# A change to a kernel

A Trainium2 kernel in raw Bass. Each change is traced through the code before it is run; then its result is given, and at the end why.

## The inputs

From the reference program:

~~~python
D_MODEL = 1024
BATCH = 1
SEQ = 512
DEPTH = 2
GRID_W = 64
CTX_LEN = 256
N_MIXERS = 2
N_RET_LAYERS = (DEPTH + 1) // 2
N_CONV_LAYERS = DEPTH // 2
RET_HEADS = 4
RET_QK_DIM = D_MODEL // RET_HEADS
RET_V_DIM = 2 * RET_QK_DIM
RET_QK_TOTAL = RET_HEADS * RET_QK_DIM
RET_V_TOTAL = RET_HEADS * RET_V_DIM
RET_IN_DIM = 2 * RET_QK_TOTAL + 2 * RET_V_TOTAL
RET_CHUNK = 128
ROPE_AXES = (64, 96, 96)
ROPE_THETA = 10000.0
CONV_WIDTH = 31
N_EXPERTS = 64
TOP_K = 8
N_GROUPS = 8
TOPK_GROUPS = 4
EXPERT_DIM = 256
SHARED_DIM = 256
ROUTE_SCALE = 2.5
MOE_BLOCK = 128
NORM_EPS = 1e-6
LN_EPS = 1e-5
kernel_name = 'hybrid_retention_conformer_moe_dit'
_drawn_inputs = setup_inputs
def setup_inputs(seed: int = 0) -> dict:
    key = jax.random.key(seed)
    ks = jax.random.split(key, 32)
    def nrm(k, shape, scale):
        return jax.random.normal(k, shape, jnp.float32) * scale
    D = D_MODEL
    p = 1.0 - 2.0 ** (-5.0 - np.arange(RET_HEADS))
    decay_base = jnp.asarray(np.log(p / (1.0 - p)), jnp.float32)
    return {
        'x': nrm(ks[0], (BATCH, SEQ, D), 1.0),
        'c': nrm(ks[1], (BATCH, D), 1.0),
        'ctx': nrm(ks[2], (BATCH, CTX_LEN, D), 1.0),
        'c_ctx': nrm(ks[3], (D,), 1.0),
        'mod_w': nrm(ks[4], (DEPTH, D, 6 * D), 0.5 * D ** -0.5),
        'mod_b': nrm(ks[5], (DEPTH, 6 * D), 0.02),
        'norms': 1.0 + nrm(ks[6], (DEPTH, 4, D), 0.05),
        'ret_w_in': nrm(ks[7], (N_RET_LAYERS, D, RET_IN_DIM), D ** -0.5),
        'ret_w_out': nrm(ks[8], (N_RET_LAYERS, RET_V_TOTAL, D), RET_V_TOTAL ** -0.5),
        'ret_decay': decay_base[None, None, :] + nrm(ks[9], (N_RET_LAYERS, 2, RET_HEADS), 0.1),
        'conv_w1': nrm(ks[10], (N_CONV_LAYERS, D, 2 * D), D ** -0.5),
        'conv_b1': nrm(ks[11], (N_CONV_LAYERS, 2 * D), 0.02),
        'conv_dw': nrm(ks[12], (N_CONV_LAYERS, CONV_WIDTH, D), CONV_WIDTH ** -0.5),
        'conv_b_dw': nrm(ks[13], (N_CONV_LAYERS, D), 0.02),
        'conv_ln_g': 1.0 + nrm(ks[14], (N_CONV_LAYERS, D), 0.05),
        'conv_ln_b': nrm(ks[15], (N_CONV_LAYERS, D), 0.02),
        'conv_w2': nrm(ks[16], (N_CONV_LAYERS, D, D), D ** -0.5),
        'conv_b2': nrm(ks[17], (N_CONV_LAYERS, D), 0.02),
        'moe_router': nrm(ks[18], (DEPTH, D, N_EXPERTS), D ** -0.5),
        'moe_bias': nrm(ks[19], (DEPTH, N_EXPERTS), 0.01),
        'moe_w1': nrm(ks[20], (DEPTH, N_EXPERTS, D, EXPERT_DIM), D ** -0.5),
        'moe_w3': nrm(ks[21], (DEPTH, N_EXPERTS, D, EXPERT_DIM), D ** -0.5),
        'moe_w2': nrm(ks[22], (DEPTH, N_EXPERTS, EXPERT_DIM, D), EXPERT_DIM ** -0.5),
        'shared_w1': nrm(ks[23], (DEPTH, D, SHARED_DIM), D ** -0.5),
        'shared_w3': nrm(ks[24], (DEPTH, D, SHARED_DIM), D ** -0.5),
        'shared_w2': nrm(ks[25], (DEPTH, SHARED_DIM, D), SHARED_DIM ** -0.5),
    }
def setup_inputs(seed=0):
    import zlib
    import numpy as np
    out = dict(_drawn_inputs(seed))
    spreads = {}
    factors = {'conv_b1': 3.302, 'conv_ln_b': 3.652, 'conv_b2': 2.819}
    for name, (base, spread) in spreads.items():
        noise = np.random.default_rng([zlib.crc32(name.encode()), seed]).standard_normal(out[name].shape)
        drawn = base * np.exp(spread * noise) if base else spread * noise
        out[name] = __import__('jax').numpy.asarray(drawn.astype(out[name].dtype))
    for name, factor in factors.items():
        out[name] = (out[name] * factor).astype(out[name].dtype)
    return out
~~~

## The kernel

This version passes the check below. Parts that the changes do not touch are left out, as marked.

~~~python
from contextlib import ExitStack
import numpy as np
import concourse.bass as bass
from concourse import mybir
ALU = mybir.AluOpType
ACT = mybir.ActivationFunctionType
AX = mybir.AxisListType
F32 = mybir.dt.float32
I32 = mybir.dt.int32
ds = bass.ds
P = 128
D = 1024
KT = D // P
SEQ = 512
CTX = 256
NT = SEQ // P
# ... lines 17 to 21 left out
MODW = 6 * D
TAPS = 31
HALO = TAPS // 2
NE = 64
TOPK = 8
NG = 8
PER = NE // NG
F = 256
FT = F // P
ROUTE_SCALE = 2.5
BLOCKS = 98
# ... lines 33 to 37 left out
C_ID = 0
C_TRI = C_ID + P
C_TRII = C_TRI + P
C_ONE = C_TRII + P
# ... lines 42 to 47 left out
C_EPS = C_THR + NT
# ... lines 49 to 51 left out
MOD_PARTS = [(0, 0, 3, 1, (None, 0, 1)), (0, 3, 3, 1, (None, 2, 3)), (1, 0, 2, 1, (None, 0)), (1, 2, 4, 2, (1, None, 2, 3))]
DB = D // P
# ... lines 54 to 78 left out
    for part, (_, _, _, scale, _) in enumerate(MOD_PARTS):
# ... lines 80 to 82 left out
    def __init__(self, eng, sem):
        self.eng, self.sem, self.n = eng, sem, 0
# ... lines 85 to 88 left out
    def then(self, ins):
        self.eng.wait_ge(self.sem, self.done(ins))
# ... lines 91 to 97 left out
def build(nc, x, c, ctx, c_ctx, mod_w, mod_b, norms, ret_w_in, ret_w_out, ret_decay,
# ... lines 99 to 101 left out
    with ExitStack() as stack:
# ... lines 103 to 108 left out
        u_rows = [nc.dram_tensor(f"u_rows{i}", [SEQ, D], F32, kind="Internal").ap() for i in range(2)]
# ... lines 110 to 112 left out
        modb = sb("modb", MODW)[:, :].rearrange("p (r d) -> p r d", r=6)
        uT = sb("uT", KT * SEQ)[:, :].rearrange("p (t n) -> p t n", t=KT)
        ring_all = sb("ring", 4 * KT * W)
        ring = [ring_all[:, s * KT * W:(s + 1) * KT * W] for s in range(4)]
        col = sb("col", 160)
        arena_cols = 18700
        arena = sb("arena", arena_cols)
        ps = stack.enter_context(nc.psum_tensor("ps", [P, 8, W], F32))
        ident = cst[:, C_ID:C_ID + P]
# ... lines 122 to 124 left out
        eps_norm = cst[:, C_EPS:C_EPS + 1]
        eps_ln = cst[:, C_EPS + 1:C_EPS + 2]
        ss = col[:, 0:8]
        sd = col[:, 8:16]
        rs = col[:, 16:24]
        dec = col[:, 24:32]
# ... lines 131 to 136 stand in the diff
            assert off + n <= arena_cols
            return arena[:, off:off + n]
        yT = view(0, 8192).rearrange("p (c n) -> p c n", c=4 * HEADS)
        ctx_x = view(0, 2048).rearrange("p (j d) -> p j d", j=2)
        cmod = view(2048, 2048).rearrange("p (r d) -> p r d", r=2)
        uTc = view(8192, 2048).rearrange("p (t n) -> p t n", t=KT)
# ... lines 143 to 149 left out
        ubuf = view(14848, 2048).rearrange("p (s d) -> p s d", s=2)
        junk = view(16896, 1024)
# ... lines 152 to 156 left out
            def __init__(self, at, blocks, conds, products):
                self.bias, self.norm = view(at, P)[0:blocks], view(at + P, P)[0:blocks]
                self.rows = view(at + 2 * P, conds * P).rearrange("p (r n) -> p r n", r=conds)[0:blocks]
                self.blocks, self.conds, self.products = blocks, conds, products[0:conds, 0:blocks * P]
# ... lines 161 to 163 left out
        zin = view(0, KT * (SEQ + 2 * HALO)).rearrange("p (c n) -> p c n", c=KT)
        cacc = view(4352, 4096).rearrange("p (c n) -> p c n", c=KT)
        sgate = view(8448, 1024).rearrange("p (s n) -> p s n", s=2)
        chp = view(9472, 8 * 36).rearrange("p (c k) -> p c k", c=KT)
        chrow = view(9760, 1024)
        b2row = view(10784, 1024)
        mu = view(11808, 512)
        lrs = view(12320, 512)
        lsq = view(12832, 1024).rearrange("p (s n) -> p s n", s=2)
# ... lines 173 to 178 stand in the diff
        oh_b = view(2048, 4 * TOPK * BLOCKS).rearrange("p (s k w b) -> p s k w b", s=2, k=TOPK, w=2)
        yb = view(4096, 2048).rearrange("p (s d) -> p s d", s=2)
        macc = view(6144, 4096).rearrange("p (j d) -> p j d", j=NT)
        mubuf = view(10240, 2048).rearrange("p (s d) -> p s d", s=2)
        hsT = view(12288, 1024).rearrange("p (f n) -> p f n", f=FT)
        sgs = view(13312, 1024).rearrange("p (f n) -> p f n", f=FT)
# ... lines 185 to 188 left out
        mjunk = view(13312, 1024)
# ... lines 190 to 196 left out
        bias = small(64)
# ... lines 198 to 223 left out
        is_pad = small(BLOCKS)
        tok_idx = small(BLOCKS).bitcast(I32)
# ... lines 226 to 231 stand in the diff
                    w[:, 4096:6144].rearrange("p (f d) -> p f d", f=FT))
        s_const, s_c, s_x, s_ctx, s_decay = (sem(n) for n in ("const_in", "c_in", "x_in", "ctx_in", "decay_in"))
# ... lines 234 to 237 left out
        s_mps, s_mcp, s_mraw, s_mback, s_mrow, s_mout = (sem(n) for n in ("mod_product", "mod_copied", "mod_products_stored", "mod_blocks_in",
                                                                          "mod_rows", "mod_stored"))
        s_modm, s_modf, s_cmod = sem("mod_mixer_in"), sem("mod_ffn_in"), sem("ctx_mod_in")
        s_dve, s_act, s_pool = sem("dve_steps"), sem("act_steps"), sem("pool_steps")
# ... lines 242 to 251 stand in the diff
        s_qkr = sem("qk_rotated")
# ... lines 253 to 265 left out
        s_cy = sem("conv_w2_product")
        class MoeFixed:
            def __init__(self, t):
                self.wr, self.bias = sem(t + "router_in"), sem(t + "bias_in")
                self.urow = [sem(t + f"u_stored{s}") for s in range(2)]
                self.logit, self.score = sem(t + "logits"), sem(t + "scores")
                self.sel, self.cnt, self.nblk = sem(t + "selected"), sem(t + "counts"), sem(t + "blocks")
                self.pos, self.started, self.blk = sem(t + "slots"), sem(t + "started"), sem(t + "block_experts")
                self.ctrl = sem(t + "control")
                self.zero, self.zeroed = sem(t + "zero"), sem(t + "spare_rows_zeroed")
                self.oh, self.list, self.tok = sem(t + "one_hots"), sem(t + "lists"), sem(t + "token_index")
                self.init = sem(t + "sums_started")
                self.sums = [sem(t + f"sums_in{j}") for j in range(NT)]
                self.sw = sem(t + "shared_in")
                self.sup, self.ssg, self.sh = sem(t + "shared_up"), sem(t + "shared_silu"), sem(t + "shared_h")
                self.sy, self.sacc = sem(t + "shared_y"), sem(t + "shared_sum")
                self.tail = sem(t + "blocks_done")
        class MoeLoop:
            def __init__(self, t):
                self.w1 = [sem(t + f"w1_in{s}") for s in range(2)]
                self.w3 = [sem(t + f"w3_in{s}") for s in range(2)]
                self.w2 = [sem(t + f"w2_in{s}") for s in range(2)]
                self.idx = sem(t + "index")
                self.xg = [sem(t + f"x_gathered{s}") for s in range(2)]
                self.xt = sem(t + "x_turned")
                self.xc = sem(t + "xT")
                self.g1 = sem(t + "gate_product")
                self.up = sem(t + "up_product")
                self.sg = sem(t + "gate_silu")
                self.hm = sem(t + "expert_h")
                self.ht = sem(t + "expert_h_turned")
                self.hc = sem(t + "expert_hT")
                self.y = sem(t + "expert_y")
                self.yc = sem(t + "expert_y_copied")
                self.yo = sem(t + "expert_y_added")
        mf = MoeFixed("moe_")
# ... lines 302 to 309 left out
        panel = [r.rearrange("p (t n) -> p t n", t=KT) for r in ring]
# ... lines 311 to 325 left out
        def _(sp):
# ... lines 327 to 339 left out
            sp.dma_start(ctx_x, ctx[0].rearrange("(j p) d -> p j d", p=P)).then_inc(s_ctx, 16)
            sp.dma_start(h, x[0].rearrange("(j p) d -> p j d", p=P)).then_inc(s_x, 16)
# ... lines 342 to 345 left out
            sp.dma_start(cmod.rearrange("p r d -> p (r d)"), mod_rows[0, 1, 0:2 * D].partition_broadcast(P)).then_inc(s_cmod, 16)
# ... lines 347 to 357 stand in the diff
                sp.dma_start(wg, win[:, :, ds(hd * DV + 4 * D, DV)]).then_inc(s_wg, 16)
            sp.wait_ge(s_mout, 48)
            sp.dma_start(modb[:, 3:6, :].rearrange("p r d -> p (r d)"), mod_rows[0, 0, 3 * D:6 * D].partition_broadcast(P)).then_inc(s_modf, 16)
# ... lines 361 to 364 left out
            sp.wait_ge(s_g, HEADS * 4)
# ... lines 366 to 389 stand in the diff
                    e = sp.value_load(ctrl[0:1, ds(b, 1)] if not isinstance(b, int) else ctrl[0:1, b:b + 1], min_val=0, max_val=NE - 1)
                    w1, w3, w2 = expert(s)
                    sp.dma_start(w1, moe_w1[i].rearrange("e (p t) f -> p e (t f)", t=KT)[:, ds(e, 1), :].rearrange("p e (t f) -> p (e t) f", t=KT)).then_inc(m.w1[s], 16)
                    sp.dma_start(w3, moe_w3[i].rearrange("e (p t) f -> p e (t f)", t=KT)[:, ds(e, 1), :].rearrange("p e (t f) -> p (e t) f", t=KT)).then_inc(m.w3[s], 16)
                    return w2, e
                def load2(s, w2, e):
                    sp.dma_start(w2, moe_w2[i].rearrange("e (p f) d -> p e (f d)", f=FT)[:, ds(e, 1), :].rearrange("p e (f d) -> p (e f) d", f=FT)).then_inc(m.w2[s], 16)
# ... lines 397 to 406 left out
                with sp.Fori(1, pairs) as it:
                    for s in range(2):
                        after(sp, m.up, it * 2 + (s - 1))
                        w2, e = load(s, it * 2 + s)
                        after(sp, m.y, it * 2 + (s - 1))
                        load2(s, w2, e)
# ... lines 413 to 419 stand in the diff
                sp.dma_start(panel[s], cw1[:, :, s * W:(s + 1) * W]).then_inc(s_cw1[s], 16)
            for r, a in enumerate([conv_dw[0], conv_b_dw, conv_ln_g, conv_ln_b, conv_b1[0:1, 0:D], conv_b1[0:1, D:2 * D]]):
                r0 = 0 if r == 0 else TAPS - 1 + r
                n = TAPS if r == 0 else 1
                sp.dma_start(chrow[r0:r0 + n, :], a).then_inc(s_crow, 16)
            sp.dma_start(b2row, conv_b2[0].partition_broadcast(P)).then_inc(s_cb2, 16)
            cw2 = conv_w2[0].rearrange("(c p) n -> p c n", p=P)
            sp.wait_ge(s_cag, 4)
            for s in range(2):
                sp.dma_start(panel[2 * s], cw2[:, :, s * W:(s + 1) * W]).then_inc(s_cw2[s], 16)
            load_mod_rows(sp, 3)
            sp.wait_ge(s_cag, KT)
            for n in range(8):
                if n >= 2:
                    sp.wait_ge(s_mps, 20 + n - 1)
# ... lines 435 to 441 stand in the diff
            sp.wait_ge(s_out, 16 * NT)
        @block.gpsimd
        def _(pool):
            def mod_store(part):
                layer, first, _, _, norm_of = MOD_PARTS[part]
# ... lines 447 to 508 left out
            moe(1, "conv")
# ... lines 510 to 538 stand in the diff
                act.activation(band, band, ACT.Exp).then_inc(s_bexp, 1)
                after(act, s_o, hd * 4)
                for m in range(KEYT):
                    after(act, s_v, hd * KEYT + (m + 1))
                    act.activation(V[:, m, :], ps[:, 5 + m % 3, :], ACT.Copy).then_inc(s_vc, 1)
# ... lines 544 to 547 left out
                for m in range(4):
                    after(act, s_o, hd * 4 + (m + 1))
# ... lines 550 to 564 stand in the diff
                        act.activation(mod_part[2].products[:, n * W:(n + 1) * W], ps[0:1, 4 + n, :], ACT.Copy).then_inc(s_mcp, 1)
                act.wait_ge(mf.logit, i + 1)
                act.activation(score, ps[:, 4, 0:NT * NE].rearrange("p (j e) -> p j e", j=NT), ACT.Sigmoid).then_inc(mf.score, 1)
                for f in range(FT):
                    act.wait_ge(mf.sup, i * 2 * FT + f + 1)
                    act.activation(sgs[:, f, :], ps[:, f, :], ACT.Silu).then_inc(mf.ssg, 1)
                for j in range(NT):
                    act.wait_ge(mf.sy, i * 2 * NT + 2 * j + 2)
                    act.activation(macc[:, j, :], ps[:, 2 * (j % 2):2 + 2 * (j % 2), :].rearrange("p b n -> p (b n)"), ACT.Copy)\
                        .then_inc(mf.sacc, 1)
                if i == 0:
                    act.wait_ge(s_mout, 64)
                act.wait_ge(mf.ctrl, i + 1)
                pairs = act.value_load(ctrl[0:1, BLOCKS:BLOCKS + 1], min_val=1, max_val=PAIRS)
                for it in peeled(act, pairs):
                    for s in range(2):
                        after(act, m.g1, it * 2 + (s + 1))
                        act.activation(ex_g[:, s, :], ps[:, 0, 0:F], ACT.Silu).then_inc(m.sg, 1)
                        after(act, m.ht, it * 2 + (s + 1))
                        act.activation(ex_hT[:, s], ps[:, 4, 0:F].rearrange("p (f n) -> p f n", f=FT), ACT.Copy).then_inc(m.hc, 1)
                        after(act, m.y, it * 2 + (s + 1))
# ... lines 586 to 596 stand in the diff
            for cc in range(KT):
# ... lines 598 to 600 left out
                act.activation(sgate[:, cc % 2, :], ps[:, 2 * (cc % 2) + 1, :], ACT.Sigmoid, bias=chp[:, cc, 35:36]).then_inc(s_csg, 1)
# ... lines 602 to 606 left out
            for cc in range(KT):
# ... lines 608 to 610 left out
                act.activation(lsq[:, cc % 2, :], cacc[:, cc, :], ACT.Square).then_inc(s_lsq, 1)
            act.wait_ge(s_lvar, KT)
            act.activation(lrs, ps[:, 5, :], ACT.Sqrt, bias=eps_ln, scale=1.0 / D).then_inc(s_lsd, 1)
            for cc in range(KT):
# ... lines 615 to 634 stand in the diff
                    last = pe.matmul(out[0:conds, :], c_act[:, t, 0:conds], w[:, t, :], start=(t == 0), stop=(t == KT - 1))
                last.then_inc(s_mps, 1)
            pe.wait_ge(s_cact, 1)
            for n in range(9):
                if n >= 3:
# ... lines 640 to 648 stand in the diff
                mod_product(panel[n % 3], s_mw[n % 3], n // 3 * 16 + 16, 1, ps[:, 4 + n % 3, :])
# ... lines 650 to 704 left out
                last.then_inc(s_oss, 1)
# ... lines 706 to 711 stand in the diff
                        last = pe.matmul(ps[:, 2 * j + half, :], yT[:, cc, j * P:(j + 1) * P], wo[cc // 4][:, cc % 4, half * W:(half + 1) * W],
                                         start=(cc == 0), stop=(cc == 4 * HEADS - 1))
# ... lines 714 to 724 stand in the diff
                    pe.wait_ge(s_mcp, 13)
                for j in range(NT):
                    for t in range(KT):
                        last = pe.matmul(ps[:, 4, j * NE:(j + 1) * NE], uT[:, t, j * P:(j + 1) * P], wr[:, t, :],
                                         start=(t == 0), stop=(t == KT - 1))
# ... lines 730 to 741 stand in the diff
# ... lines 742 to 752 left out
# ... lines 753 to 758 stand in the diff
                        pe.wait_ge(mf.sacc, i * NT + j - 1)
                    for half in range(2):
                        for f in range(FT):
# ... lines 762 to 773 stand in the diff
# ... lines 774 to 783 left out
                for it in peeled(pe, pairs):
                    for s in range(2):
                        w1, w3, w2 = expert(s)
# ... lines 787 to 805 left out
                        for half in range(2):
                            for f in range(FT):
                                last = pe.matmul(ps[:, 5 + half, :], ex_hT[:, s, f, :], w2[:, f, half * W:(half + 1) * W],
# ... lines 809 to 815 stand in the diff
                last = pe.transpose(ps[:, 4, cc * 36:(cc + 1) * 36], chrow[0:36, cc * P:(cc + 1) * P], ident[0:36, 0:36])
# ... lines 817 to 841 left out
            for s in range(2):
# ... lines 843 to 852 stand in the diff
        @block.vector
        def _(dve):
            st = Steps(dve, s_dve)
            MUL, ADD, SUB, MAX, MIN = ALU.mult, ALU.add, ALU.subtract, ALU.max, ALU.min
# ... lines 857 to 861 left out
            def mod_finish(part):
                b = mod_part[part]
                dve.wait_ge(s_const, 16)
                dve.wait_ge(s_mbias[part % 2], mod_in[part])
                dve.wait_ge(s_mback, 16 * mod_conds[part])
                st.then(dve.tensor_tensor(b.rows, b.rows, b.bias.unsqueeze(1).to_broadcast([b.blocks, b.conds, P]), ADD))
# ... lines 868 to 890 stand in the diff
            st.then(dve.tensor_scalar(dec_t[1], dec, -1.0, None, MUL))
# ... lines 892 to 903 left out
            st.then(dve.scalar_tensor_tensor(r2, q, -2.0, d2, MUL, ADD))
            st.then(dve.tensor_copy(lgf, r2[:, 0:4]))
# ... lines 906 to 918 stand in the diff
# ... lines 919 to 923 left out
            for hd in peeled(dve, HEADS):
# ... lines 925 to 964 left out
                for cc in range(4):
                    if cc:
                        after(dve, s_yT, hd * 4 + cc)
                    ins = dve.tensor_tensor(otmp, ps[:, 4 + cc, :], orstd, MUL)
# ... lines 969 to 983 stand in the diff
                st.done(dve.memset(grep[:, :, 4:8], -MARK))
                dve.wait_ge(mf.score, i + 1)
                dve.wait_ge(mf.bias, i * 16 + 16)
# ... lines 987 to 1035 left out
                dve.wait_ge(mf.blk, i + 1)
# ... lines 1037 to 1046 stand in the diff
                for j in range(NT):
                    st.done(dve.tensor_scalar(wn[:, j, :], wn[:, j, :], wsum[:, 4 + j:5 + j], ROUTE_SCALE, MUL, MUL))
# ... lines 1049 to 1056 left out
                st.then(dve.tensor_scalar(slot_bi, slot_i, 7, None, ALU.logical_shift_right))
# ... lines 1058 to 1063 stand in the diff
                    oh, ow = oh_b[:, j % 2, :, 0, :], oh_b[:, j % 2, :, 1, :]
                    st.done(dve.tensor_tensor(oh_r[:, j % 2], iota.unsqueeze(1).to_broadcast([P, TOPK, P]),
                                              slot_r[:, j].unsqueeze(2).to_broadcast([P, TOPK, P]), ALU.is_equal))
                    st.then(dve.tensor_tensor(oh, iota[:, 0:BLOCKS].unsqueeze(1).to_broadcast([P, TOPK, BLOCKS]),
# ... lines 1068 to 1073 stand in the diff
                st.done(dve.scalar_tensor_tensor(sum_idx, ps[:, 7, 0:BLOCKS], -1.0, is_pad, ADD, ADD))
                dve.wait_ge(s_dve, st.n)
                dve.tensor_scalar(tok_idx, ps[:, 7, 0:BLOCKS], -1.0, 0.0, ADD, MAX).then_inc(mf.tok, 1)
# ... lines 1077 to 1082 left out
                for it in peeled(dve, pairs):
                    for s in range(2):
                        after(dve, m.sg, it * 2 + (s + 1))
# ... lines 1086 to 1096 stand in the diff
            dve.wait_ge(s_ccol, 1)
# ... lines 1098 to 1129 left out
            for cc in range(KT):
                dve.wait_ge(s_lcen, KT)
# ... lines 1132 to 1143 stand in the diff
        'moe_router', 'moe_bias', 'moe_w1', 'moe_w3', 'moe_w2', 'shared_w1', 'shared_w3', 'shared_w2']
# ... lines 1145 to 1154 left out
~~~

## The check

Each version is built for the chip and then run in the instruction-level simulator with its race detector on. The run must end, and the outputs must be finite and agree with the reference within bounds. A version can fail by a data race, a semaphore race, a deadlock, NaN or inf, wrong values, a read of memory that it has not written, or a refusal by the build. The simulator fills memory that was never written with NaN and refuses most reads of bytes that still belong to an earlier tile.

## Change 1, to the kernel above

~~~diff
--- before.py
+++ after.py
@@ -131,6 +131,9 @@
         dec_t = [col[:, 32 + 8 * i:40 + 8 * i] for i in range(6)]
         lgf = col[:, 80:84]
         nlgb = col[:, 84:88]
+        y_ss = col[:, 128:132]
+        y_sd = col[:, 132:136]
+        y_rs = col[:, 136:140]
         c_raw = col[:, 96:112].rearrange("p (r t) -> p r t", r=2)
         c_act = col[:, 112:128].rearrange("p (t r) -> p t r", r=2)
         def view(off, n):
@@ -173,6 +176,7 @@
         ybuf = view(13856, 4096).rearrange("p (j d) -> p j d", j=NT)
         cubuf = view(0, 2048).rearrange("p (s d) -> p s d", s=2)
         cjunk = view(2048, 1024)
+        cmubuf = view(4352, 2048).rearrange("p (s d) -> p s d", s=2)
         xg = view(0, 2048).rearrange("p (s d) -> p s d", s=2)
         xT = view(2048, 2048).rearrange("p (s t n) -> p s t n", s=2, t=KT)
         oh_r = view(0, 2048).rearrange("p (s k r) -> p s k r", s=2, k=TOPK)
@@ -226,6 +230,7 @@
         sum_idx = small(BLOCKS).bitcast(I32)
         wslot = small(BLOCKS)
         zero = small(P)
+        moe_u = (mubuf, cmubuf)
         def expert(s):
             w = ring_all[:, s * 6144:(s + 1) * 6144]
             return (w[:, 0:2048].rearrange("p (t f) -> p t f", t=KT), w[:, 2048:4096].rearrange("p (t f) -> p t f", t=KT),
@@ -242,10 +247,12 @@
         s_log = sem("decay_exp")
         s_nrms, s_nu, s_ntp, s_ncp = (sem(n) for n in ("norm_rms", "norm_u", "norm_turned", "norm_uT"))
         class Norm:
-            def __init__(self, stage, tile):
-                self.stage, self.tile = stage, tile
-        n_ctx, n_mix, n_moe = Norm(0, 0), [Norm(1, 2), Norm(3, 10)], [Norm(2, 6), Norm(4, 14)]
+            def __init__(self, tile):
+                self.tile = tile
+        n_ctx, n_mix, n_moe = Norm(0), [Norm(2), Norm(10)], [Norm(6), Norm(14)]
         s_y, s_yrms, s_h = sem("mixer_y"), sem("y_rms"), sem("h_added")
+        SLOW = (("y", 0), ("n", 0), ("y", 1), ("n", 1), ("t", 0), ("y", 2), ("n", 2), ("t", 1), ("y", 3), ("n", 3), ("t", 2), ("t", 3))
+        FAST = (("y", 0), ("y", 1), ("n", 0), ("y", 2), ("n", 1), ("t", 0), ("y", 3), ("n", 2), ("t", 1), ("n", 3), ("t", 2), ("t", 3))
         h_base = {"ret": 0, "moe0": 2 * NT, "conv": 4 * NT, "moe1": 6 * NT}
         s_wqk, s_wv, s_wg = sem("qk_panel_in"), sem("v_panel_in"), sem("g_panel_in")
         s_q, s_k, s_kc = sem("q_product"), sem("k_product"), sem("kctx_product")
@@ -347,11 +354,13 @@
             sp.dma_start(modb[:, 0:3, :].rearrange("p r d -> p (r d)"), mod_rows[0, 0, 0:3 * D].partition_broadcast(P)).then_inc(s_modm, 16)
             for n in range(9, 12):
                 mod_panel(n)
-            sp.wait_ge(s_mps, 12)
+            sp.wait_ge(s_mps, 10)
             for hd in peeled(sp, HEADS):
                 after(sp, s_kc, hd)
                 sp.dma_start(wqk[:, :, 0:DK], win[:, :, ds(hd * DK, DK)]).then_inc(s_wqk, 16)
                 sp.dma_start(wqk[:, :, DK:2 * DK], win[:, :, ds(hd * DK + D, DK)]).then_inc(s_wqk, 16)
+                if isinstance(hd, int):
+                    sp.wait_ge(s_mps, 12)
                 after(sp, s_v, hd * KEYT)
                 sp.dma_start(wv, win[:, :, ds(hd * DV + 2 * D, DV)]).then_inc(s_wv, 16)
                 after(sp, s_g, hd * 4)
@@ -366,24 +375,25 @@
             sp.dma_start(wo[2], wo_dram[2]).then_inc(s_wo[2], 16)
             sp.wait_ge(s_o, HEADS * 4)
             sp.dma_start(wo[3], wo_dram[3]).then_inc(s_wo[3], 16)
-            def moe(i, mixer, mixer_y):
+            def moe(i, mixer):
                 m = mo[i]
+                w1, w3, w2 = expert(1)
+                sp.wait_ge(s_y if i == 0 else s_cy, NT)
+                sp.dma_start(w1, shared_w1[i].rearrange("(p t) f -> p t f", t=KT)).then_inc(mf.sw, 16)
+                sp.dma_start(w3, shared_w3[i].rearrange("(p t) f -> p t f", t=KT)).then_inc(mf.sw, 16)
+                sp.dma_start(w2, shared_w2[i].rearrange("(p f) d -> p f d", f=FT)).then_inc(mf.sw, 16)
                 sp.wait_ge(s_h, h_base[mixer] + 2 * NT)
                 sp.dma_start(wr, moe_router[i].rearrange("(p t) e -> p t e", t=KT)).then_inc(mf.wr, 16)
                 sp.dma_start(bias, moe_bias[i].partition_broadcast(P)).then_inc(mf.bias, 16)
                 if i == 0:
                     load_mod_rows(sp, 2)
-                w1, w3, w2 = expert(1)
-                sp.dma_start(w1, shared_w1[i].rearrange("(p t) f -> p t f", t=KT)).then_inc(mf.sw, 16)
-                sp.dma_start(w3, shared_w3[i].rearrange("(p t) f -> p t f", t=KT)).then_inc(mf.sw, 16)
-                sp.dma_start(w2, shared_w2[i].rearrange("(p f) d -> p f d", f=FT)).then_inc(mf.sw, 16)
                 if i == 0:
                     sp.wait_ge(mf.zero, 1)
                     sp.dma_start(sum_rows[SEQ:SEQ + P, :].rearrange("p (r z) -> p r z", z=P), zero.unsqueeze(1).to_broadcast([P, D // P, P]))\
                         .then_inc(mf.zeroed, 16)
                 for j in range(NT):
                     sp.wait_ge(s_nu, n_moe[i].tile + j + 1)
-                    sp.dma_start(u_rows[i][j * P:(j + 1) * P, :], mubuf[:, j % 2, :]).then_inc(mf.urow[j % 2], 16)
+                    sp.dma_start(u_rows[i][j * P:(j + 1) * P, :], moe_u[i][:, j % 2, :]).then_inc(mf.urow[j % 2], 16)
                 sp.wait_ge(mf.ctrl, i + 1)
                 pairs = sp.value_load(ctrl[0:1, BLOCKS:BLOCKS + 1], min_val=1, max_val=PAIRS)
                 def load(s, b):
@@ -413,7 +423,7 @@
                 sp.wait_ge(mf.tail, i + 1)
                 for j in range(NT):
                     sp.dma_start(macc[:, j, :], sum_rows[j * P:(j + 1) * P, :]).then_inc(mf.sums[j], 16)
-            moe(0, "ret", None)
+            moe(0, "ret")
             sp.wait_ge(s_h, h_base["moe0"] + 2 * NT)
             cw1 = conv_w1[0].rearrange("(p t) n -> p t n", t=KT)
             for s in (0, 2, 1, 3):
@@ -435,7 +445,7 @@
                 sp.dma_start(panel[1 + 2 * (n % 2)], mod_w_p[1][:, :, 2 * D + n * W:2 * D + (n + 1) * W]).then_inc(s_mw[n % 2], 16)
             sp.wait_ge(s_mout, 80)
             sp.dma_start(modb[:, 2:6, :].rearrange("p r d -> p (r d)"), mod_rows[1, 0, 2 * D:6 * D].partition_broadcast(P)).then_inc(s_modf, 16)
-            moe(1, "conv", None)
+            moe(1, "conv")
             for j in range(NT):
                 sp.wait_ge(s_h, h_base["moe1"] + 2 * (j + 1))
                 sp.dma_start(out[0, j * P:(j + 1) * P, :], h[:, j, :]).then_inc(s_out, 16)
@@ -510,29 +520,40 @@
         @block.scalar
         def _(act):
             st = Steps(act, s_act)
-            def rms(ns, tiles, src, junk, ready):
-                for j in range(tiles):
-                    ready(j)
-                    st.then(act.activation(junk, src(j), ACT.Square, accum_out=ss[:, j:j + 1]))
-                act.activation(sd[:, 0:tiles], ss[:, 0:tiles], ACT.Sqrt, bias=eps_norm, scale=1.0 / D).then_inc(ns, 1)
-            def to_uT(ns, tiles, dst):
-                for j in range(tiles):
-                    act.wait_ge(s_ntp, ns.tile + j + 1)
-                    act.activation(dst[:, :, j * P:(j + 1) * P],
-                                   ps[:, 2 * (j % 2):2 * (j % 2) + 2, :].rearrange("p b (t n) -> p (b t) n", n=P), ACT.Copy)\
-                        .then_inc(s_ncp, 1)
+            def rms(src, junk, total, root, signal):
+                st.then(act.activation(junk, src, ACT.Square, accum_out=total))
+                act.activation(root, total, ACT.Sqrt, bias=eps_norm, scale=1.0 / D).then_inc(signal, 1)
+            def to_uT(ns, j, dst):
+                act.wait_ge(s_ntp, ns.tile + j + 1)
+                act.activation(dst[:, :, j * P:(j + 1) * P],
+                               ps[:, 2 * (j % 2):2 * (j % 2) + 2, :].rearrange("p b (t n) -> p (b t) n", n=P), ACT.Copy)\
+                    .then_inc(s_ncp, 1)
+            def between(order, key, ns, y, y_ready, y_junk, junk):
+                for step, j in order:
+                    if step == "y":
+                        y_ready(j)
+                        rms(y(j), y_junk, y_ss[:, j:j + 1], y_sd[:, j:j + 1], s_yrms)
+                    elif ns is not None and step == "n":
+                        act.wait_ge(s_h, h_base[key] + 2 * j + 2)
+                        rms(h[:, j, :], junk, ss[:, j:j + 1], sd[:, j:j + 1], s_nrms)
+                    elif ns is not None:
+                        to_uT(ns, j, uT)
             act.wait_ge(s_c, 32)
             act.activation(c_act.rearrange("p t r -> p r t"), c_raw, ACT.Silu).then_inc(s_cact, 1)
+            act.wait_ge(s_const, 16)
+            act.wait_ge(s_ctx, 16)
+            for j in range(2):
+                rms(ctx_x[:, j, :], junk, ss[:, 4 + j:5 + j], sd[:, 4 + j:5 + j], s_nrms)
+            act.wait_ge(s_x, 16)
+            for j in range(NT):
+                rms(h[:, j, :], junk, ss[:, j:j + 1], sd[:, j:j + 1], s_nrms)
             act.wait_ge(s_decay, 16)
             act.wait_ge(s_log, 1)
             act.activation(dec_t[1], dec_t[0], ACT.Exp, scale=-1.0).then_inc(s_log, 1)
-            act.wait_ge(s_const, 16)
-            act.wait_ge(s_ctx, 16)
-            rms(s_nrms, 2, lambda j: ctx_x[:, j, :], junk, lambda j: None)
-            to_uT(n_ctx, 2, uTc)
-            act.wait_ge(s_x, 16)
-            rms(s_nrms, NT, lambda j: h[:, j, :], junk, lambda j: None)
-            to_uT(n_mix[0], NT, uT)
+            for j in range(2):
+                to_uT(n_ctx, j, uTc)
+            for j in range(NT):
+                to_uT(n_mix[0], j, uT)
             act.wait_ge(s_mout, 48)
             for hd in peeled(act, HEADS):
                 after(act, s_band, hd + 1)
@@ -550,15 +571,10 @@
                     act.activation(osq[:, m, :], ps[:, 4 + m, :], ACT.Square).then_inc(s_osq, 1)
                 after(act, s_oss, hd + 1)
                 act.activation(orstd, ps[:, 3, :], ACT.Sqrt, bias=eps_norm, scale=1.0 / DV).then_inc(s_ord, 1)
-            def residual(key, src, junk, per_tile):
-                rms(s_yrms, NT, src, junk, per_tile)
-            residual("ret", lambda j: ps[:, 2 * j:2 * j + 2, :].rearrange("p b n -> p (b n)"), junk,
-                     lambda j: act.wait_ge(s_y, j + 1))
+            between(SLOW, "ret", n_moe[0], lambda j: ps[:, 2 * j:2 * j + 2, :].rearrange("p b n -> p (b n)"),
+                    lambda j: act.wait_ge(s_y, j + 1), junk, mjunk)
             def moe(i, mixer):
                 m = mo[i]
-                act.wait_ge(s_h, h_base[mixer] + 2 * NT)
-                rms(s_nrms, NT, lambda j: h[:, j, :], mjunk, lambda j: None)
-                to_uT(n_moe[i], NT, uT)
                 if i == 0:
                     for n in range(4):
                         act.wait_ge(s_mps, 12 + 2 * n + 2)
@@ -586,11 +602,9 @@
                         after(act, m.yo, it * 32 + (s - 1) * 16 if not isinstance(it, int) else 0)
                         act.activation(yb[:, s, :], ps[:, 5:7, :].rearrange("p b n -> p (b n)"), ACT.Copy,
                                        scale=wslot[:, ds(it * 2 + s, 1)] if not isinstance(it, int) else wslot[:, s:s + 1]).then_inc(m.yc, 1)
-                residual(f"moe{i}", lambda j: macc[:, j, :], mjunk, lambda j: act.wait_ge(mf.sums[j], i * 16 + 16))
+                between(FAST, f"moe{i}", n_mix[1] if i == 0 else None, lambda j: macc[:, j, :],
+                        lambda j: act.wait_ge(mf.sums[j], i * 16 + 16), mjunk, cjunk)
             moe(0, "ret")
-            act.wait_ge(s_h, h_base["moe0"] + 2 * NT)
-            rms(s_nrms, NT, lambda j: h[:, j, :], cjunk, lambda j: None)
-            to_uT(n_mix[1], NT, uT)
             act.wait_ge(s_ccolp, 1)
             act.activation(chp, ps[:, 4, 0:KT * 36].rearrange("p (c k) -> p c k", c=KT), ACT.Copy).then_inc(s_ccol, 1)
             act.wait_ge(s_ccol, 1)
@@ -615,20 +629,19 @@
                 act.wait_ge(s_lnx, cc + 1)
                 act.activation(zin[:, cc, 0:SEQ], cacc[:, cc, :], ACT.Silu, bias=chp[:, cc, 33:34], scale=chp[:, cc, 32:33])\
                     .then_inc(s_lnu, 1)
-            residual("conv", lambda j: ybuf[:, j, :], sgate.rearrange("p s n -> p (s n)"),
-                     lambda j: act.wait_ge(s_y, NT + j + 1))
+            between(SLOW, "conv", n_moe[1], lambda j: ybuf[:, j, :], lambda j: act.wait_ge(s_y, NT + j + 1),
+                    sgate.rearrange("p s n -> p (s n)"), sgate.rearrange("p s n -> p (s n)"))
             moe(1, "conv")
         @block.tensor
         def _(pe):
-            def turn(ns, tiles, src, first):
-                for j in range(tiles):
-                    pe.wait_ge(s_nu, ns.tile + j + 1)
-                    if j >= 2:
-                        pe.wait_ge(s_ncp, ns.tile + j - 1)
-                    for t in range(KT):
-                        last = pe.transpose(ps[:, 2 * (j % 2) + t // 4, (t % 4) * P:(t % 4 + 1) * P],
-                                            src(j).rearrange("n (p t) -> n t p", t=KT)[:, t, :], ident)
-                    last.then_inc(s_ntp, 1)
+            def turn(ns, j, src):
+                pe.wait_ge(s_nu, ns.tile + j + 1)
+                if j >= 2:
+                    pe.wait_ge(s_ncp, ns.tile + j - 1)
+                for t in range(KT):
+                    last = pe.transpose(ps[:, 2 * (j % 2) + t // 4, (t % 4) * P:(t % 4 + 1) * P],
+                                        src[:, j % 2, :].rearrange("n (p t) -> n t p", t=KT)[:, t, :], ident)
+                last.then_inc(s_ntp, 1)
             def mod_product(w, loaded, count, conds, out):
                 after(pe, loaded, count)
                 for t in range(KT):
@@ -640,9 +653,11 @@
                     pe.wait_ge(s_mcp, n - 2)
                 mod_product(panel[n % 3], s_mw[n % 3], n // 3 * 16 + 16, 2 if n < 6 else 1, ps[:, 4 + n % 3, :])
             pe.wait_ge(s_const, 16)
-            turn(n_ctx, 2, lambda j: ubuf[:, j % 2, :], True)
+            for j in range(2):
+                turn(n_ctx, j, ubuf)
             pe.wait_ge(s_ncp, n_ctx.tile + 2)
-            turn(n_mix[0], NT, lambda j: ubuf[:, j % 2, :], True)
+            for j in range(NT):
+                turn(n_mix[0], j, ubuf)
             pe.wait_ge(s_ncp, n_mix[0].tile + NT)
             for n in range(9, 12):
                 pe.wait_ge(s_mcp, n - 2)
@@ -706,6 +721,8 @@
             pe.wait_ge(s_yT, HEADS * 4)
             pe.wait_ge(s_ord, HEADS)
             for j in range(NT):
+                if j >= 2:
+                    turn(n_moe[0], j - 2, mubuf)
                 for half in range(2):
                     for cc in range(4 * HEADS):
                         pe.wait_ge(s_wo[cc // 4], 16)
@@ -714,11 +731,12 @@
                 last.then_inc(s_y, 1)
             def moe(i, mixer):
                 m = mo[i]
-                pe.wait_ge(s_h, h_base[mixer] + 2 * NT)
+                turn(n_moe[i], 2, moe_u[i])
                 if i == 0:
+                    pe.wait_ge(s_h, h_base[mixer] + 2 * NT)
                     for n in range(8):
                         mod_product(half_panel[n % 2], s_mwh[n % 2], n // 2 * 16 + 16, 1, ps[:, 4 + n // 2, n % 2 * F:(n % 2 + 1) * F])
-                turn(n_moe[i], NT, lambda j: mubuf[:, j % 2, :], False)
+                turn(n_moe[i], 3, moe_u[i])
                 pe.wait_ge(s_ncp, n_moe[i].tile + NT)
                 pe.wait_ge(mf.wr, i * 16 + 16)
                 if i == 0:
@@ -730,12 +748,12 @@
                 last.then_inc(mf.logit, 1)
                 w1, w3, w2 = expert(1)
                 pe.wait_ge(mf.sw, i * 48 + 48)
-                for wi, w in enumerate((w1, w3)):
-                    for f in range(FT):
-                        for t in range(KT):
-                            last = pe.matmul(ps[:, 2 * wi + f, :], w[:, t, :].rearrange("p (m f) -> p f m", f=FT)[:, f, :], uT[:, t, :],
-                                             start=(t == 0), stop=(t == KT - 1))
-                        last.then_inc(mf.sup, 1)
+                def shared_up(wi, f):
+                    for t in range(KT):
+                        last = pe.matmul(ps[:, 2 * wi + f, :], (w1, w3)[wi][:, t, :].rearrange("p (m f) -> p f m", f=FT)[:, f, :], uT[:, t, :],
+                                         start=(t == 0), stop=(t == KT - 1))
+                    last.then_inc(mf.sup, 1)
+                shared_up(0, 0)
                 pe.wait_ge(mf.sel, i * NT + NT)
                 if i == 0:
                     pe.wait_ge(s_mcp, 16)
@@ -753,6 +771,14 @@
                 pe.matmul(ps[0:1, 6, 256:257], ones[0:NE, 0:1], cnt[0:NE, 4:5], start=True, stop=True).then_inc(mf.started, 1)
                 pe.wait_ge(mf.started, i * 3 + 3)
                 pe.matmul(ps[0:1, 6, 300:300 + BLOCKS], ones[0:NE, 0:1], started[0:NE, 0:BLOCKS], start=True, stop=True).then_inc(mf.blk, 1)
+                for wi, f in ((0, 1), (1, 0), (1, 1)):
+                    shared_up(wi, f)
+                for j in range(NT):
+                    pe.wait_ge(mf.oh, i * NT + j + 1)
+                    for k in range(TOPK):
+                        last = pe.matmul(ps[:, 7, 0:2 * BLOCKS], oh_r[:, j % 2, k, :], oh_b[:, j % 2, k].rearrange("p w b -> p (w b)"),
+                                         start=(j == 0 and k == 0), stop=(j == NT - 1 and k == TOPK - 1))
+                    last.then_inc(mf.list, 1)
                 pe.wait_ge(mf.sh, (i + 1) * FT)
                 for j in range(NT):
                     if j >= 2:
@@ -762,12 +788,6 @@
                             last = pe.matmul(ps[:, 2 * (j % 2) + half, :], hsT[:, f, j * P:(j + 1) * P], w2[:, f, half * W:(half + 1) * W],
                                              start=(f == 0), stop=(f == FT - 1))
                         last.then_inc(mf.sy, 1)
-                for j in range(NT):
-                    pe.wait_ge(mf.oh, i * NT + j + 1)
-                    for k in range(TOPK):
-                        last = pe.matmul(ps[:, 7, 0:2 * BLOCKS], oh_r[:, j % 2, k, :], oh_b[:, j % 2, k].rearrange("p w b -> p (w b)"),
-                                         start=(j == 0 and k == 0), stop=(j == NT - 1 and k == TOPK - 1))
-                    last.then_inc(mf.list, 1)
                 pe.wait_ge(mf.sacc, (i + 1) * NT)
                 pe.wait_ge(mf.ctrl, i + 1)
                 pairs = pe.value_load(ctrl[0:1, BLOCKS:BLOCKS + 1], min_val=1, max_val=PAIRS)
@@ -809,7 +829,8 @@
                                                  start=(f == 0), stop=(f == FT - 1))
                         last.then_inc(m.y, 1)
             moe(0, "ret")
-            turn(n_mix[1], NT, lambda j: cubuf[:, j % 2, :], False)
+            for j in range(NT):
+                turn(n_mix[1], j, cubuf)
             pe.wait_ge(s_ncp, n_mix[1].tile + NT)
             pe.wait_ge(s_crow, 16 * 6)
             for cc in range(KT):
@@ -843,10 +864,10 @@
                 pe.wait_ge(s_cw2[s], 16)
             for j in range(NT):
                 if j >= 2:
-                    pe.wait_ge(s_y, NT + j - 1)
+                    turn(n_moe[1], j - 2, cmubuf)
                 for half in range(2):
                     for cc in range(KT):
-                        last = pe.matmul(ps[:, 2 * (j % 2) + half, :], zin[:, cc, j * P:(j + 1) * P], panel[2 * half][:, cc, :],
+                        last = pe.matmul(ps[:, 2 * j + half, :], zin[:, cc, j * P:(j + 1) * P], panel[2 * half][:, cc, :],
                                          start=(cc == 0), stop=(cc == KT - 1))
                 last.then_inc(s_cy, 1)
             moe(1, "conv")
@@ -868,23 +889,30 @@
                 for cond in range(b.conds):
                     dve.scalar_tensor_tensor(b.rows[:, cond, :], b.rows[:, cond, :], cst[0:b.blocks, C_ONEPLUS + part:C_ONEPLUS + part + 1],
                                              b.norm, ADD, MUL).then_inc(s_mrow, 1)
-            def norm_modulate(ns, tiles, src, scale, shift, dst, free):
-                dve.wait_ge(s_nrms, ns.stage + 1)
-                st.then(dve.reciprocal(rs[:, 0:tiles], sd[:, 0:tiles]))
-                for j in range(tiles):
-                    if j >= 2:
-                        free(j)
-                    st.then(dve.scalar_tensor_tensor(dst(j), src(j), rs[:, j:j + 1], scale, MUL, MUL))
-                    dve.tensor_tensor(dst(j), dst(j), shift, ADD).then_inc(s_nu, 1)
-            def residual(key, src, gate, tmp):
-                dve.wait_ge(s_yrms, h_base[key] // (2 * NT) + 1)
-                st.then(dve.reciprocal(rs[:, 0:NT], sd[:, 0:NT]))
-                for j in range(NT):
-                    if j >= 1:
-                        dve.wait_ge(s_h, h_base[key] + 2 * j)
-                    dve.scalar_tensor_tensor(tmp, src(j), rs[:, j:j + 1], gate, MUL, MUL).then_inc(s_h, 1)
-                    dve.wait_ge(s_h, h_base[key] + 2 * j + 1)
-                    dve.tensor_tensor(h[:, j, :], h[:, j, :], tmp, ADD).then_inc(s_h, 1)
+            def norm_modulate(ns, j, root, src, scale, shift, dst):
+                dve.wait_ge(s_nrms, ns.tile + j + 1)
+                st.then(dve.reciprocal(rs[:, root:root + 1], sd[:, root:root + 1]))
+                if j >= 2:
+                    dve.wait_ge(s_ntp, ns.tile + j - 1)
+                st.then(dve.scalar_tensor_tensor(dst[:, j % 2, :], src, rs[:, root:root + 1], scale, MUL, MUL))
+                dve.tensor_tensor(dst[:, j % 2, :], dst[:, j % 2, :], shift, ADD).then_inc(s_nu, 1)
+            def residual(key, j, y, gate, tmp):
+                dve.wait_ge(s_yrms, h_base[key] // 2 + j + 1)
+                st.then(dve.reciprocal(y_rs[:, j:j + 1], y_sd[:, j:j + 1]))
+                dve.scalar_tensor_tensor(tmp, y, y_rs[:, j:j + 1], gate, MUL, MUL).then_inc(s_h, 1)
+                dve.wait_ge(s_h, h_base[key] + 2 * j + 1)
+                dve.tensor_tensor(h[:, j, :], h[:, j, :], tmp, ADD).then_inc(s_h, 1)
+            def between(order, key, ns, y, gate, tmp, rows, dst, stored):
+                for step, j in order:
+                    if step == "y":
+                        if j:
+                            dve.wait_ge(s_h, h_base[key] + 2 * j)
+                        residual(key, j, y(j), gate, tmp)
+                    elif step == "n" and ns is not None:
+                        dve.wait_ge(s_h, h_base[key] + 2 * j + 2)
+                        if j >= 2 and stored is not None:
+                            dve.wait_ge(mf.urow[j % 2], stored)
+                        norm_modulate(ns, j, j, h[:, j, :], modb[:, rows + 1, :], modb[:, rows, :], dst)
             mod_copy(0, range(6))
             mod_finish(0)
             dve.wait_ge(s_decay, 16)
@@ -906,13 +934,14 @@
             st.then(dve.tensor_scalar(nlgb, r2[:, 4:8], -1.0, None, MUL))
             dve.wait_ge(s_cmod, 16)
             dve.wait_ge(s_ctx, 16)
-            norm_modulate(n_ctx, 2, lambda j: ctx_x[:, j, :], cmod[:, 1, :], cmod[:, 0, :], lambda j: ubuf[:, j % 2, :], None)
+            for j in range(2):
+                norm_modulate(n_ctx, j, 4 + j, ctx_x[:, j, :], cmod[:, 1, :], cmod[:, 0, :], ubuf)
             mod_copy(1, range(3))
             dve.wait_ge(s_ntp, n_ctx.tile + 2)
             dve.wait_ge(s_x, 16)
             dve.wait_ge(s_modm, 16)
-            norm_modulate(n_mix[0], NT, lambda j: h[:, j, :], modb[:, 1, :], modb[:, 0, :], lambda j: ubuf[:, j % 2, :],
-                          lambda j: dve.wait_ge(s_ntp, n_mix[0].tile + j - 1))
+            for j in range(NT):
+                norm_modulate(n_mix[0], j, j, h[:, j, :], modb[:, 1, :], modb[:, 0, :], ubuf)
             dve.wait_ge(s_nu, n_mix[0].tile + NT)
             dve.wait_ge(s_ntp, n_mix[0].tile + NT)
             dve.wait_ge(s_const, 16)
@@ -969,15 +998,12 @@
                     st.then(ins)
                     dve.tensor_tensor(yT[:, ds(hd * 4 + cc, 1), :].rearrange("p o n -> p (o n)"), otmp, sgT[:, cc, :], MUL).then_inc(s_yT, 1)
             st.n = base + HEADS * per_head
-            residual("ret", lambda j: ps[:, 2 * j:2 * j + 2, :].rearrange("p b n -> p (b n)"), modb[:, 2, :], junk)
+            dve.wait_ge(s_modf, 16)
+            between(SLOW, "ret", n_moe[0], lambda j: ps[:, 2 * j:2 * j + 2, :].rearrange("p b n -> p (b n)"), modb[:, 2, :], junk,
+                    3, mubuf, 16)
             def moe(i, mixer):
                 m = mo[i]
                 dve.wait_ge(s_h, h_base[mixer] + 2 * NT)
-                dve.wait_ge(s_modf, i * 16 + 16)
-                def free(j):
-                    dve.wait_ge(s_ntp, n_moe[i].tile + j - 1)
-                    dve.wait_ge(mf.urow[j % 2], i * (32) + 16)
-                norm_modulate(n_moe[i], NT, lambda j: h[:, j, :], modb[:, 4, :], modb[:, 3, :], lambda j: mubuf[:, j % 2, :], free)
                 if i == 0:
                     mod_finish(2)
                 st.done(dve.memset(gsx[:, :, NG:NG + 4], -MARK))
@@ -1037,10 +1063,6 @@
                 st.done(dve.tensor_scalar(ctrl[0:1, 0:BLOCKS], ps[0:1, 6, 300:300 + BLOCKS], float(NE - 1), None, MIN))
                 after(dve, s_dve, st.n)
                 dve.tensor_scalar(ctrl[0:1, BLOCKS:BLOCKS + 1], ps[0:1, 6, 256:257], 0.5, 0.25, MUL, ADD).then_inc(mf.ctrl, 1)
-                for f in range(FT):
-                    dve.wait_ge(mf.ssg, i * FT + f + 1)
-                    dve.wait_ge(mf.sup, i * 2 * FT + FT + f + 1)
-                    dve.tensor_tensor(hsT[:, f, :], ps[:, 2 + f, :], sgs[:, f, :], MUL).then_inc(mf.sh, 1)
                 st.then(dve.tensor_tensor(wn, score, sel, MUL))
                 st.then(dve.tensor_reduce(wsum[:, 0:NT], wn, AX.X, ADD))
                 st.then(dve.reciprocal(wsum[:, 4:8], wsum[:, 0:NT]))
@@ -1058,6 +1080,8 @@
                 st.done(dve.tensor_copy(slot_r.rearrange("p j k -> p (j k)"), slot_ri))
                 st.then(dve.tensor_copy(slot_b.rearrange("p j k -> p (j k)"), slot_bi))
                 iota = cst[:, C_IOTA:C_IOTA + P]
+                for s in range(2):
+                    dve.wait_ge(mf.urow[s], i * 32 + 32)
                 for j in range(NT):
                     if j >= 2:
                         dve.wait_ge(mf.list, i * NT + j - 1)
@@ -1068,6 +1092,10 @@
                                               slot_b[:, j].unsqueeze(2).to_broadcast([P, TOPK, BLOCKS]), ALU.is_equal))
                     st.then(dve.tensor_tensor(ow, oh, wk[:, j].unsqueeze(2).to_broadcast([P, TOPK, BLOCKS]), MUL))
                     dve.tensor_scalar(oh, oh, cst[:, C_TOK + j:C_TOK + j + 1], None, MUL).then_inc(mf.oh, 1)
+                for f in range(FT):
+                    dve.wait_ge(mf.ssg, i * FT + f + 1)
+                    dve.wait_ge(mf.sup, i * 2 * FT + FT + f + 1)
+                    dve.tensor_tensor(hsT[:, f, :], ps[:, 2 + f, :], sgs[:, f, :], MUL).then_inc(mf.sh, 1)
                 dve.wait_ge(mf.list, (i + 1) * NT)
                 st.done(dve.tensor_copy(wslot, ps[:, 7, BLOCKS:2 * BLOCKS]))
                 st.then(dve.tensor_scalar(is_pad, ps[:, 7, 0:BLOCKS], 0.0, cst[:, C_DUMP:C_DUMP + 1], ALU.is_equal, MUL))
@@ -1086,11 +1114,11 @@
                         after(dve, m.up, it * 2 + (s + 1))
                         dve.tensor_tensor(ex_h[:, s, :], ps[:, 1, 0:F], ex_g[:, s, :], MUL).then_inc(m.hm, 1)
                         copy_xT(1 - s, it * 2 + (s + 2))
-                residual(f"moe{i}", lambda j: macc[:, j, :], modb[:, 5, :], mubuf[:, 0, :])
+                if i == 0:
+                    dve.wait_ge(s_modm, 32)
+                between(FAST, f"moe{i}", n_mix[1] if i == 0 else None, lambda j: macc[:, j, :], modb[:, 5, :], mubuf[:, 0, :],
+                        0, cubuf, None)
             moe(0, "ret")
-            dve.wait_ge(s_modm, 32)
-            norm_modulate(n_mix[1], NT, lambda j: h[:, j, :], modb[:, 1, :], modb[:, 0, :], lambda j: cubuf[:, j % 2, :],
-                          lambda j: dve.wait_ge(s_ntp, n_mix[1].tile + j - 1))
             dve.wait_ge(s_ntp, n_mix[1].tile + NT)
             st.done(dve.memset(zin[:, :, 0:HALO], 0.0))
             st.done(dve.memset(zin[:, :, HALO + SEQ:2 * HALO + SEQ], 0.0))
@@ -1132,12 +1160,13 @@
                 dve.wait_ge(s_lsq, cc + 1)
                 dve.tensor_tensor(cacc[:, cc, :], cacc[:, cc, :], lrs, MUL).then_inc(s_lnx, 1)
             dve.wait_ge(s_cb2, 16)
-            for j in range(NT):
+            dve.wait_ge(s_modf, 32)
+            def conv_y(j):
                 dve.wait_ge(s_cy, j + 1)
-                dve.tensor_tensor(ybuf[:, j, :], ps[:, 2 * (j % 2):2 * (j % 2) + 2, :].rearrange("p b n -> p (b n)"), b2row, ADD)\
-                    .then_inc(s_y, 1)
-            dve.wait_ge(s_modf, 32)
-            residual("conv", lambda j: ybuf[:, j, :], modb[:, 2, :], chrow)
+                dve.tensor_tensor(ybuf[:, j, :], ps[:, 2 * j:2 * j + 2, :].rearrange("p b n -> p (b n)"), b2row, ADD).then_inc(s_y, 1)
+                dve.wait_ge(s_y, NT + j + 1)
+                return ybuf[:, j, :]
+            between(SLOW, "conv", n_moe[1], conv_y, modb[:, 2, :], chrow, 3, cmubuf, 48)
             moe(1, "conv")
 _INS = ['x', 'c', 'ctx', 'c_ctx', 'mod_w', 'mod_b', 'norms', 'ret_w_in', 'ret_w_out', 'ret_decay',
         'conv_w1', 'conv_b1', 'conv_dw', 'conv_b_dw', 'conv_ln_g', 'conv_ln_b', 'conv_w2', 'conv_b2',
~~~

### Trace

**Step 1. The diff in order.**
- Columns: `y_ss`, `y_sd`, `y_rs` at col 128:140 (`col` is 160 wide).
- `cmubuf = view(4352, 2048)`, arena 4352 to 6400; `moe_u = (mubuf, cmubuf)`.
- `Norm` keeps only `tile`; `SLOW` and `FAST` list steps y (residual), n (norm), t (copy to uT).
- SP: `s_mps` wait falls from 12 to 10 before the wqk loads, with 12 before wv.
- SP `moe`: the shared weights load first, behind `s_y` or `s_cy`; `u_rows` stores read `moe_u[i]`.
- ACT: `rms` and `to_uT` become per tile; `between` interleaves them; the initial norms move ahead of the decay exp.
- PE: `turn` is per tile, placed inside both projection loops; shared_up is split; lists move before shared y; conv y uses banks 2j.
- DVE: per-tile `norm_modulate` and `residual`, `between`, `urow` waits, the hsT products moved after the one-hots.

**Step 2. New columns and tile counts.** Initial ACT increments of `s_nrms`: two ctx tiles give 1, 2; four x tiles give 3 to 6. DVE waits `ns.tile + j + 1`: n_ctx 1, 2; n_mix[0] 3 to 6; n_moe[0] 7 to 10; n_mix[1] 11 to 14; n_moe[1] 15 to 18. The counts agree. `s_yrms` waits `h_base // 2 + j + 1`: ret 1 to 4, moe0 5 to 8, conv 9 to 12, moe1 13 to 16. They agree also. The ctx roots use `sd[:, 4:6]`, written by ACT as `sd[:, 4 + j:5 + j]` and read with root `4 + j`.

**Step 3. Wqk loads behind `s_mps` 10.** Products n = 9, 10, 11 read panels 0, 1, 2. Count 10 means that n = 9 has finished with panel 0. Wqk needs 4096 columns, one panel; its printed definition is left out. Wv waits for 12 on the peeled trip. Nothing printed contradicts this.

**Step 4. PSUM in the ret projection.** y tile j occupies banks 2j, 2j+1. At j = 2 PE runs `turn(n_moe[0], 0, mubuf)` into banks 0, 1. Could y tile 0 still be in use there? The turn waits `s_nu >= 7`; DVE raises that in n0, after `dve.wait_ge(s_h, 2)`, so residual 0 has read the banks, and ACT's square of them came before `s_yrms` 1. At j = 3, turn 1 goes into banks 2, 3 after y1 by the same chain. The banks are clear.

**Step 5. Junk shared by ACT and DVE in ret.** `junk` is both ACT's y scratch and DVE's `tmp`. ACT's y1 comes after its n0, which waits `s_h >= 2`, the end of residual 0. DVE's residual 1 waits `s_yrms >= 2`, after ACT's write. The use alternates properly.

**Step 6. The four queues through SLOW for ret, by hand.** Question: does each wait have an increment that can be reached?

PE: projections 0 and 1 raise `s_y` to 2; turn 0 waits `s_nu >= 7`.
ACT: y0, n0, y1, n1, then t0, which waits `s_ntp >= 7`.
DVE: y0 takes `s_h` to 2. n0 raises `s_nu` to 7. y1 takes `s_h` to 4. n1 raises `s_nu` to 8. "t" does nothing on DVE.
PE: turn 0 raises `s_ntp` to 7, projection 2 raises `s_y` to 3, turn 1 raises `s_ntp` to 8, projection 3 raises `s_y` to 4.
ACT: t0 copied, y2 raises `s_yrms` to 3.
DVE: y2 takes `s_h` to 6. Next is ("n", 2):

`if j >= 2 and stored is not None: dve.wait_ge(mf.urow[j % 2], stored)`

with `stored` = 16 for ret, so DVE waits `mf.urow[0] >= 16`.

**Step 7. Who raises `mf.urow[0]`?** The SP stream does:

`sp.dma_start(u_rows[i][j * P:(j + 1) * P, :], moe_u[i][:, j % 2, :]).then_inc(mf.urow[j % 2], 16)`

The SP lines before it, in order, are `sp.wait_ge(s_y if i == 0 else s_cy, NT)`, three shared loads, then

`sp.wait_ge(s_h, h_base[mixer] + 2 * NT)`

With `h_base["ret"]` = 0 this is `s_h >= 8`. The `s_y` part passes, since step 6 brings it to 4. The `s_h` part needs residual 3 complete. `s_h` is raised only in DVE's `residual`, twice per tile, and stands at 6 after y2.

Residual 3 is ("y", 3), which follows ("n", 2) in `SLOW`. DVE is one instruction stream, and its wait on `urow[0]` stands before y3. So DVE waits for a store that SP has not issued, and SP waits for a residual that DVE has not reached.

**Step 8. Is there a way out of the cycle?** Could another queue raise `urow`? The name appears in the printed code only in the SP store and in DVE waits; parts of the gpsimd stream are left out, but they are unchanged. In the old code the SP store alone supplies 16 for j = 0 and 16 for j = 2, matching the old `i * (32) + 16` wait and the new `i * 32 + 32` one. A second incrementer would break those totals. Could `s_h` start higher? It is fresh at h_base 0, and its increments match the bases 0, 8, 16, 24.

In the old text the norm began after all four residuals, after `dve.wait_ge(s_h, h_base[mixer] + 2 * NT)`, so SP's gate was already open when `free(2)` waited. The interleaving puts n2 before y3 while SP's gate keeps the full count. The cycle holds on every schedule; no timing opens it.

**Step 9. The conv stage.** There `stored` = 48 and `urow[0]` holds 32 after moe 0. SP waits `s_h >= 16 + 8 = 24` before its stores, while n2 stands at `s_h` = 22. The same cycle is present, but later.

**Step 10. FAST after moe 0.** `stored` is None, so n2 waits only on `s_ntp`; PE turns n_mix[1] tiles in order and ACT's t0 precedes y3. No cycle there.

**Step 11. Cmubuf overlaps.** It shares arena bytes with `oh_b` (2048 to 5184), `yb`, and macc's first 256 columns. DVE waits `mf.urow[s] >= i * 32 + 32` before the first one-hot. macc's first write follows `mf.sy`, which follows `mf.sh`, now after the one-hot loop. Those reads by the stores are thus closed. It also covers cacc tiles, read by ACT's Silu before conv y is made; that ordering goes through the zin product.

**Step 12. Weighing.** The remaining places show no certain fault, and any race in left-out views would be only possible. The cycle of steps 6 to 8 is certain and is reached at the first MoE norm. The forecast is a hang: DVE at `urow[0] >= 16`, SP at `s_h >= 8`, and the other engines queued behind them.

Verdict before the run: it deadlocks (chance of passing: 3 in 100).

### Result

The version deadlocked.

~~~text
DeadlockException: Deadlock detected!
simulate(): machine quiescent with 17 timeline(s) still parked — deadlock:
  core 0 I-147: parked on SemWait { wait: SyncWait { sync_type: semaphore, id: 132, ant_name: Some("h_added"), wait_mode: sem_ge_imm, wait_value: Some(8), wait_reg: None }, receive_overhead_ns: 0 }
  core 0 I-2285: parked on SemWait { wait: SyncWait { sync_type: semaphore, id: 127, ant_name: Some("norm_u"), wait_mode: sem_ge_imm, wait_value: Some(9), wait_reg: None }, receive_overhead_ns: 12 }
  core 0 I-3857: parked on SemWait { wait: SyncWait { sync_type: semaphore, id: 183, ant_name: Some("moe_u_stored0"), wait_mode: sem_ge_imm, wait_value: Some(16), wait_reg: None }, receive_overhead_ns: 11 }
[cut]
~~~

## Trying a fix

Steps 6 to 8 found this cycle: I-147 is SP at `h_added` 8, I-3857 is DVE at `moe_u_stored0` 16, and I-2285 at `norm_u` 9 is PE's queued turn 2. The message is cut. Moving the stores above SP's gate also mends step 9's conv copy.

~~~diff
--- before.py
+++ after.py
@@ -383,4 +383,7 @@
                 sp.dma_start(w3, shared_w3[i].rearrange("(p t) f -> p t f", t=KT)).then_inc(mf.sw, 16)
                 sp.dma_start(w2, shared_w2[i].rearrange("(p f) d -> p f d", f=FT)).then_inc(mf.sw, 16)
+                for j in range(NT):
+                    sp.wait_ge(s_nu, n_moe[i].tile + j + 1)
+                    sp.dma_start(u_rows[i][j * P:(j + 1) * P, :], moe_u[i][:, j % 2, :]).then_inc(mf.urow[j % 2], 16)
                 sp.wait_ge(s_h, h_base[mixer] + 2 * NT)
                 sp.dma_start(wr, moe_router[i].rearrange("(p t) e -> p t e", t=KT)).then_inc(mf.wr, 16)
@@ -392,7 +395,4 @@
                     sp.dma_start(sum_rows[SEQ:SEQ + P, :].rearrange("p (r z) -> p r z", z=P), zero.unsqueeze(1).to_broadcast([P, D // P, P]))\
                         .then_inc(mf.zeroed, 16)
-                for j in range(NT):
-                    sp.wait_ge(s_nu, n_moe[i].tile + j + 1)
-                    sp.dma_start(u_rows[i][j * P:(j + 1) * P, :], moe_u[i][:, j % 2, :]).then_inc(mf.urow[j % 2], 16)
                 sp.wait_ge(mf.ctrl, i + 1)
                 pairs = sp.value_load(ctrl[0:1, BLOCKS:BLOCKS + 1], min_val=1, max_val=PAIRS)
~~~

The first two stores need only `s_nu` 7 and 8, reached at `s_h` 4, and `s_y` 4 needs only turns 0 and 1. They release n2 and n3, whose counts release the last two stores. Totals stay 32 per layer. Router, bias and zero loads now follow norm 3; nothing printed needs them sooner. A later fault hidden by the hang, such as a left-out load behind `s_modm` 32, is the main risk. Chance of passing: 77 in 100.

The patched version passed the check.

The run confirms that the cycle is gone and that the check passes; the patched version was not run on a chip. The patch cures the fault and keeps the `urow` waits. Since all four stores follow the wait for `s_y` or `s_cy` at `NT`, DVE's n2 now waits for the last projection, so part of the change's overlap is lost. Router, bias and zero transfers follow norm 3, and so does `load_mod_rows(sp, 2)` in layer 0, which the try does not name.

## Why change 1 failed

A wait must not need, directly or through another queue, what its own queue supplies only after it: SP's store lies behind `sp.wait_ge(s_h, h_base[mixer] + 2 * NT)`, a count that includes the later residual. Before change 1, DVE itself waited for that count before its norm, so all residuals were done before any `urow` wait.

On a chip, not run, this would hang too: the code's waits cannot be met, and the Trainium skill's page on debugging hangs lists unsatisfiable semaphore waits as a cause.

The trace in hindsight. Steps 6 to 8 decided it. Step 10 is false as written where it says that n2 after moe 0 waits only on `s_ntp`: it also waits on `s_h` and on `s_nrms`; both are raised by steps that do not need n2, so its finding of no cycle stands. Step 7's list of the SP lines before the store leaves out the loads, the `mf.zero` wait and the `s_nu` wait between SP's `s_h` wait and the store; they do not change the cycle. Step 8 is wrong that the name `urow` is printed only in the SP store and in DVE waits: `MoeFixed` also names it, where it makes the semaphores, which raises nothing. Step 8's doubt about another source of `urow` in unprinted gpsimd lines is settled by the deadlock. Step 11's cacc ordering and step 3's view rest partly on left-out lines. Step 9's second cycle, not reached in the failing version, is gone in the patched version, since the moved loop serves both layers.

To carry over. When a reordering puts a wait for another queue's instruction before a step, read that other queue up to the awaited instruction, and the queues that it waits for in turn, and check that no wait on the way needs a count that only the step, or something after it in the waiting queue, supplies.
